# A change to a kernel

A Trainium2 kernel in Tile. Each change is traced through the code before it is run; then its result is given, and at the end why.

## The inputs

From the reference program:

~~~python
D_MODEL = 1024
BATCH = 1
SEQ = 256
DEPTH = 2
EPS = 1e-6
HEAD_DIM = 64
ATTN_Q_HEADS = 8
ATTN_KV_HEADS = 2
ATTN_GROUP = ATTN_Q_HEADS // ATTN_KV_HEADS
ATTN_WIDTH = ATTN_Q_HEADS * HEAD_DIM
KV_WIDTH = ATTN_KV_HEADS * HEAD_DIM
WINDOW = 128
ATTN_BLOCK = WINDOW
ROPE_THETA = 10000.0
SSM_HEADS = 8
SSM_HEAD_DIM = 64
SSM_WIDTH = SSM_HEADS * SSM_HEAD_DIM
SSM_GROUPS = 2
SSM_HEADS_PER_GROUP = SSM_HEADS // SSM_GROUPS
SSM_STATE = 128
CONV_WIDTH = 4
CONV_CH = SSM_WIDTH + 2 * SSM_GROUPS * SSM_STATE
CHUNK = 128
MIX_WIDTH = ATTN_WIDTH + SSM_WIDTH
IN_WIDTH = ATTN_WIDTH + 2 * KV_WIDTH + SSM_WIDTH + CONV_CH + SSM_HEADS
IN_SPLITS = [ATTN_WIDTH,
             ATTN_WIDTH + KV_WIDTH,
             ATTN_WIDTH + 2 * KV_WIDTH,
             ATTN_WIDTH + 2 * KV_WIDTH + SSM_WIDTH,
             ATTN_WIDTH + 2 * KV_WIDTH + SSM_WIDTH + CONV_CH]
FFN_DIM = 2816
N_EXPERTS = 8
TOP_K = 2
EXPERT_DIM = 3584
MOE_BLOCK = 256
N_DENSE = (DEPTH + 1) // 2
~~~

The reference program's inputs, by name, type and shape:

~~~text
x: float32 [1, 256, 1024]
c: float32 [1, 1024]
positions: int32 [1, 256]
ada_w: float32 [2, 1024, 6144]
ada_b: float32 [2, 6144]
norm_mix_g: float32 [2, 1024]
norm_ffn_g: float32 [2, 1024]
w_in: float32 [2, 1024, 2312]
w_out: float32 [2, 1024, 1024]
attn_sinks: float32 [2, 8]
conv_w: float32 [2, 4, 1024]
conv_b: float32 [2, 1024]
dt_bias: float32 [2, 8]
a_log: float32 [2, 8]
d_skip: float32 [2, 8]
ssm_norm_g: float32 [2, 512]
ffn_w_gate: float32 [1, 1024, 2816]
ffn_w_up: float32 [1, 1024, 2816]
ffn_w_down: float32 [1, 2816, 1024]
router_w: float32 [1, 1024, 8]
moe_w_gate: float32 [1, 8, 1024, 3584]
moe_w_up: float32 [1, 8, 1024, 3584]
moe_w_down: float32 [1, 8, 3584, 1024]
final_norm_g: float32 [1024]
~~~

## The kernel

This version passes the check below. Parts that the changes do not touch are left out, as marked.

~~~python
import numpy as np
from contextlib import ExitStack
import concourse.bass as bass
import concourse.tile as tile
from concourse import mybir
F32 = mybir.dt.float32
F32R = mybir.dt.float32r
I32 = mybir.dt.int32
U32 = mybir.dt.uint32
AF = mybir.ActivationFunctionType
OP = mybir.AluOpType
AX = mybir.AxisListType
P = 128
D = 1024
KT = D // P
T = 256
DEPTH = 2
EPS = 1e-6
IN_W = 2312
FFN = 2816
NE = 8
ED = 3584
CAP = P
NEG = -1.0e30
RAW = 2080
RAW_BUFS = 8
SPLIT_BUFS = 5
LOOK = 2
DT_Y = 2
# ... lines 30 to 38 stand in the diff
    left = 2.0 * np.pi
    parts = []
    for bits in (9, 11, 11):
        e = np.floor(np.log2(left))
        q = 2.0 ** (e - bits + 1)
        v = np.floor(left / q) * q
        parts.append(float(v))
        left -= v
    parts.append(float(np.float32(left)))
    return parts
class Weight:
    def __init__(self, parts, nk, width):
        self.parts, self.half, self.width = parts, nk // 2, width
    def _at(self, which, k):
        t = self.parts[k // self.half][which]
        o = (k % self.half) * self.width
        return t[:, o:o + self.width]
    def hi(self, k, a=0, b=None):
# ... lines 57 to 59 left out
class Stream:
    def __init__(self, nc, raw_pool, split_pool, units):
        self.nc, self.raw_pool, self.split_pool, self.units = nc, raw_pool, split_pool, units
        self.loaded = 0
        self.held = 0
        self.spare = []
        self.borrowed = {}
        self.tiles = {}
        self.parts = {}
        self.next = 0
        self.split_to = 0
        self.split_unit = None
        self.split_half = 0
        self.split_count = 0
        self.used_count = 0
    def pump(self):
        while self.loaded < len(self.units):
# ... lines 77 to 88 left out
    def load(self, j, parts):
        base = 0
        loads = self.units[j]["loads"]
        if callable(loads):
            loads = loads()
        for t in parts:
# ... lines 95 to 110 left out
        self.tiles[j] = parts
    def lend(self, limit, parts):
        self.spare.append((limit, parts))
        self.pump()
# ... lines 115 to 122 left out
    def _split(self):
        if self.split_unit is None:
            j = self.split_to
            while j < len(self.units) and self.units[j]["kind"] != "w":
                j += 1
            if j not in self.tiles:
                return False
            self.split_unit, self.split_half = j, 0
            self.parts[j] = []
        nc, j = self.nc, self.split_unit
        h = self.units[j]["n"] // 2
        a = h * self.split_half
        hi = self.split_pool.tile([P, RAW // 2], F32R, name="hi")
        lo = self.split_pool.tile([P, RAW // 2], F32R, name="lo")
        for o, t in self.view(j, a, a + h):
            w = t.shape[-1]
            self.last_hi = nc.scalar.activation(hi[:, o:o + w], t, AF.Copy).ins
            self.last_lo = nc.vector.tensor_tensor(lo[:, o:o + w], t, hi[:, o:o + w].bitcast(F32), op=OP.subtract).ins
        self.parts[j].append((hi, lo))
        self.split_half += 1
        self.split_count += 1
        if self.split_half == 2:
# ... lines 145 to 152 stand in the diff
        u = self.units[j]
        assert u["kind"] == "w" and u["tag"] == tag, (u["tag"], tag)
        self.next += 1
        while j not in self.parts or len(self.parts[j]) < 2:
            assert self._split()
        return Weight(self.parts.pop(j), nk, u["n"] // nk)
    def used(self):
        self.used_count += 1
        self.prime()
    def take_m(self, tag):
        j = self.next
        u = self.units[j]
        assert u["kind"] == "m" and u["tag"] == tag and j in self.tiles, (u["tag"], tag)
        self.next += 1
        return j
# ... lines 168 to 174 left out
    def take_raw(self, tag):
        j = self.next
        u = self.units[j]
        assert u["kind"] == "raw" and u["tag"] == tag, (u["tag"], tag)
        self.next += 1
        return j, self.tiles[j][0]
    def release(self, j):
        if j in self.borrowed:
            self.spare.append(self.borrowed.pop(j))
# ... lines 184 to 186 left out
def trunk(ctx, tc, x, c, positions, ada_w, ada_b, norm_mix_g, norm_ffn_g, w_in, w_out, attn_sinks,
          conv_w, conv_b, dt_bias, a_log, d_skip, ssm_norm_g, ffn_w_gate, ffn_w_up, ffn_w_down,
          router_w, moe_w_gate, moe_w_up, moe_w_down, final_norm_g, inv_freq, out, dbg=None):
    nc = tc.nc
    V, A, G, PE = nc.vector, nc.scalar, nc.gpsimd, nc.tensor
    const = ctx.enter_context(tc.tile_pool(name="const", bufs=1))
    raw_pool = ctx.enter_context(tc.tile_pool(name="raws", bufs=RAW_BUFS))
    split_pool = ctx.enter_context(tc.tile_pool(name="splits", bufs=SPLIT_BUFS))
    act = ctx.enter_context(tc.tile_pool(name="act", bufs=1))
    psum = ctx.enter_context(tc.tile_pool(name="psum", bufs=1, space=bass.MemoryType.PSUM))
    def ps(tag):
        return psum.tile([P, 512], F32, name="ps_" + tag, tag=tag, bufs={"w": 3, "m": 3, "d": 1, "a": 1}[tag])
    def bcast_rows(src, n, off=0):
        return bass.AP(tensor=src.tensor, offset=src.offset + off, ap=[[0, P], [1, n]])
    units = []
    def add_w(tag, loads, n):
        units.append(dict(kind="w", tag=tag, loads=loads, n=n))
    def add_cols(tag, w2d, c0, width):
        for kh in range(2):
            src = w2d[kh * 512:(kh + 1) * 512, c0:c0 + width].rearrange("(k p) f -> p k f", p=P)
            add_w(tag, [(0, 4 * width, src)], 4 * width)
    def add_rows(tag, w2d, r0, nrow):
        src = w2d[r0:r0 + nrow * P, :].rearrange("(k p) f -> p k f", p=P)
        add_w(tag, [(0, nrow * D, src)], nrow * D)
    def add_ada(l, g, k):
        units.append(dict(kind="raw", tag=("ada", l, g, k), n=2048,
# ... lines 213 to 216 left out
    def win_units(l):
        out_ = []
        for tag, c0, width in WIN:
            if width == 256:
                src = w_in[l, :, c0:c0 + width].rearrange("(k p) f -> p k f", p=P)
                out_.append(lambda s=src, t=tag: add_w((t, l), [(0, 8 * 256, s)], 8 * 256))
            else:
                for kh in range(2):
                    src = w_in[l, kh * 512:(kh + 1) * 512, c0:c0 + width].rearrange("(k p) f -> p k f", p=P)
                    out_.append(lambda s=src, t=tag, w=width: add_w((t, l), [(0, 4 * w, s)], 4 * w))
        return out_
    def ffn_units():
        out_ = []
        def add_d(r0):
            src = ffn_w_down[0, r0:r0 + 256, :].rearrange("(k p) f -> p k f", p=P)
            out_.append(lambda s=src: add_w(("d", "ffn"), [(0, 2048, s)], 2048))
        for c0 in range(0, FFN, 256):
            for wt, tag in ((ffn_w_gate[0], "g"), (ffn_w_up[0], "u")):
                src = wt[:, c0:c0 + 256].rearrange("(k p) f -> p k f", p=P)
                out_.append(lambda s=src, t=tag: add_w((t, "ffn"), [(0, 2048, s)], 2048))
            if c0:
                add_d(c0 - 256)
        add_d(FFN - 256)
        return out_
    def add_ada_half(l, part, k2):
        src = ada_w[l, k2 * 2 * P:(k2 + 1) * 2 * P, 4096 + part * D:4096 + (part + 1) * D].rearrange("(k p) f -> p k f", p=P)
        units.append(dict(kind="raw", tag=("adah", l, part, k2), n=2048, loads=[(0, 2048, src)]))
# ... lines 244 to 247 left out
    def add_first(half, k2):
        rows = ada_w[0, k2 * 2 * P:(k2 + 1) * 2 * P, :]
        units.append(dict(kind="raw", tag=("first", half, k2), n=2048, loads=[
            (i * D, (i + 1) * D, rows[:, i * D + half * 512:i * D + half * 512 + 512].rearrange("(k p) f -> p k f", p=P))
# ... lines 252 to 257 left out
    for i, j in enumerate(FIRST):
        win0[j]()
        for k2 in FIRST_FILL.get(i, ()):
            add_first(1, k2)
        for _ in range(FILL[i]):
# ... lines 263 to 273 left out
    for i, f in enumerate(ffn_units()):
        f()
        for _ in range(ada_at[i]):
# ... lines 277 to 284 left out
    kinds = "HLHLHLHL"
    expert_at = {0: 0}
    half = P // 2
    chunks = [(c0, min(1024, ED - c0)) for c0 in range(0, ED, 1024)]
    LAST = len(chunks) - 1
    def add_m(tag, w4d, p, r0, rows, c0, width):
        def loads():
            e = expert_at[p]
            if isinstance(e, int):
                src = w4d[0, e, r0:r0 + rows, c0:c0 + width].rearrange("(k p) f -> p k f", p=P)
            else:
                src = w4d[0, bass.ds(e, 1), r0:r0 + rows, c0:c0 + width].rearrange("e (k p) f -> p (e k) f", p=P)
            return [(0, 2048, src)]
        units.append(dict(kind="w" if kinds[p] == "H" else "m", tag=(tag, p), loads=loads, n=2048))
    def add_down(p, ch):
# ... lines 300 to 316 stand in the diff
    G.iota(jp, pattern=[[1, P]], base=0, channel_multiplier=-1, allow_small_or_imprecise_dtypes=True)
    iota_t = const.tile([P, T], F32)
    G.iota(iota_t, pattern=[[1, T]], base=1, channel_multiplier=0, allow_small_or_imprecise_dtypes=True)
    ident = const.tile([P, P], F32)
    V.tensor_scalar(ident, jp, 0.0, None, op0=OP.is_equal)
    rank_at = const.tile([P, NE], F32)
    G.iota(rank_at, pattern=[[1, NE // 2], [NE // 2, 2]], base=0, channel_multiplier=0, allow_small_or_imprecise_dtypes=True)
    pick8 = const.tile([P, NE], F32)
    V.tensor_reduce(pick8, ident.rearrange("p (i c) -> p c i", i=4)[:, 0:NE, :], axis=AX.X, op=OP.add)
    tri = const.tile([P, P], F32)
    V.tensor_scalar(tri, jp, 0.0, None, op0=OP.is_ge)
    BF = mybir.dt.bfloat16
    before = const.tile([P, P], BF)
    V.tensor_scalar(before, jp, 0.0, None, op0=OP.is_gt)
    masks = act.tile([P, 2, 2 * T], BF, name="masks", tag="masks")
# ... lines 332 to 352 left out
    crow = act.tile([P, D], F32, name="crow", tag="misc")[0:8, 0:P]
    nc.scalar.dma_start(crow, bass.AP(tensor=c.tensor, offset=c.offset, ap=[[P, 8], [1, P]]))
    xtok = act.tile([P, 2, D], F32, name="xtok", tag="A8")
# ... lines 356 to 368 left out
    V.scalar_tensor_tensor(ct, cth, 1.0, ct, op0=OP.add, op1=OP.mult)
    total = act.tile([P, 2], F32, name="total", tag="ftot")
    for b in range(2):
        junk = act.tile([P, D], F32, name="junk", tag="adar")
        started = A.activation(junk, xtok[:, b, :], AF.Square, accum_out=total[:, b:b + 1])
    with tc.issue_after(started.ins):
# ... lines 375 to 382 left out
        for i, t in enumerate((attn_sinks, dt_bias, a_log, d_skip)):
# ... lines 384 to 411 left out
        V.tensor_scalar(half, half, 0.5, None, op0=OP.mult)
# ... lines 413 to 415 left out
    def angles():
# ... lines 417 to 419 left out
        tmp = act.tile([P, 8, 2, 32], F32, name="tmp", tag="rm", bufs=2)
# ... lines 421 to 444 left out
    def first_step(half, k2):
# ... lines 446 to 449 left out
        for k in range(2):
            for i in range(2):
                q = k * 2 + i
                PE.matmul(p[32 * q:32 * q + 32, :], ct[:, k2 * 2 + k:k2 * 2 + k + 1].to_broadcast([P, 32]),
                          t[:, i * D + k * 512:i * D + (k + 1) * 512], start=(k2 == 0), stop=(k2 == 3))
        S.release(j)
        if k2 == 3:
            ada_ps[1] = act.tile([P, D], F32, name="adar", tag="adar")[:, 0:512]
# ... lines 458 to 469 left out
    def ada_late(l, g, k):
        j, t = S.take_raw(("ada", l, g, k))
        if k == 0:
            ada_acc[g] = act.tile([P, 2048], F32, name="adacc", tag=("A8", "B8", "xbc")[g])
# ... lines 474 to 482 left out
    def half_late(l, part, k2):
        j, t = S.take_raw(("adah", l, part, k2))
        if k2 == 0:
            ada_acc[3] = act.tile([P, D], F32, name="adacc", tag="cx")
        acc = ada_acc[3]
        for k in range(2):
            kk = k2 * 2 + k
            tk = t[:, k * D:(k + 1) * D]
# ... lines 491 to 496 left out
        if k2 == 3:
# ... lines 498 to 500 left out
            r = act.tile([P, D], F32, name="adar", tag="adar")
# ... lines 502 to 509 left out
    def ada_out(l, g, p):
        r = act.tile([P, D], F32, name="adar", tag="adar")[:, 0:512]
# ... lines 512 to 518 left out
    def ada_half(l, part, k2):
# ... lines 520 to 523 left out
        for k in range(2):
            kk = k2 * 2 + k
            for i in range(2):
                q = k * 2 + i
                PE.matmul(p[32 * q:32 * q + 32, :], ct[:, kk:kk + 1].to_broadcast([P, 32]),
                          t[:, k * D + i * 512:k * D + (i + 1) * 512], start=(k2 == 0), stop=(k2 == 3))
        S.release(j)
        if k2 == 3:
            r = act.tile([P, D], F32, name="adar", tag="adar")[:, 0:512]
# ... lines 533 to 543 left out
    def rsqrt(ss, scale, n, tag):
# ... lines 545 to 554 left out
        for _ in range(3):
# ... lines 556 to 560 left out
    class Norm:
        def __init__(self, total=None):
            self.p, self.total = None, total
        def add(self, k):
            if self.p is None:
# ... lines 566 to 570 left out
        def rstd(self):
            if self.total is not None:
                return rsqrt(self.total, 1.0 / D, 2, "n")
# ... lines 574 to 578 left out
            return rsqrt(p2[:, 0:2], 1.0 / D, 2, "n")
# ... lines 580 to 595 left out
        hi, lo = h
# ... lines 597 to 608 left out
    def spawn(gen):
        chains.append([gen, 0])
    def tick(n=1):
        for _ in range(n):
            for ch in list(chains):
# ... lines 614 to 616 left out
                try:
                    w_ = next(ch[0])
# ... lines 619 to 621 left out
    def drain():
        while chains:
# ... lines 624 to 629 left out
    def feat_half(l, h, tag, banks, kh, mid=None, late=None):
        hi, lo = h
        w = S.take((tag, l), 4)
        for hf in range(2):
            ks = (2 * hf, 2 * hf + 1)
            if len(banks) == 3:
                for k in ks:
                    kk_ = kh * 4 + k
                    mm3(banks[2][0:8, 0:T], w.hi(k, 512, 520), w.lo(k, 512, 520), hi[:, kk_, :], lo[:, kk_, :],
                        kk_ == 0, kk_ == KT - 1)
            for i in range(4):
                b = banks[i // 2][:, (i % 2) * T:(i % 2 + 1) * T]
# ... lines 642 to 654 left out
    def feat_tile(l, h, tag):
        banks = [ps("w"), ps("w")] + [ps("m")] * (tag == "bc")
        for kh in range(2):
            feat_half(l, h, tag, banks, kh)
        return banks
    def tok_tile(l, h, tag, width):
        hi, lo = h
        bs = [ps("w"), ps("w")]
        nk = 2048 // width
        for kh in range(KT // nk):
            w = S.take((tag, l), nk)
            for hf in range(2):
                for b in range(2):
                    for k in range(hf * nk // 2, (hf + 1) * nk // 2):
                        kk_ = kh * nk + k
                        mm3(bs[b][:, 0:width], hi[:, kk_, b * P:(b + 1) * P], lo[:, kk_, b * P:(b + 1) * P],
# ... lines 671 to 681 left out
    def mixer(l, h, second=None, third=None):
        xbc = act.tile([P, 8, T], F32, name="xbc", tag="xbc")
# ... lines 684 to 693 left out
        qT = xbc[:, 0:4, :]
# ... lines 695 to 707 left out
        def rope(src, nh, b, dst):
            n = nh * 64
            m1 = act.tile([P, 512], F32, name="rm1", tag="rm", bufs=2)
            m2 = act.tile([P, 512], F32, name="rm2", tag="rm", bufs=2)
# ... lines 712 to 739 left out
        def attn_scores(n, hf):
# ... lines 741 to 743 left out
            banks = [ps("m"), ps("m")]
            for bk in banks:
                PE.matmul(bk, identb, (amask2 if n else amask4).rearrange("p a b -> p (a b)"), start=True, stop=False,
                          skip_group_check=True)
            for j in range(nh):
                i = hf * 2 + j if n else j
                for g, bk in enumerate(banks):
# ... lines 751 to 754 left out
            for g, bk in enumerate(banks):
                spawn(attn_unit(n, g, hf, bk))
        def attn_unit(n, g, hf, bk):
# ... lines 758 to 781 left out
            nb = 2 if n else 1
            for kb in range(nb):
# ... lines 784 to 787 left out
            pt = act.tile([P, nb, nh, P], F32, name="pt", tag="pt", bufs=2)
# ... lines 789 to 791 left out
            for j in range(nh):
                o_ = av[64 * (j % 2):64 * (j % 2) + 64, (j // 2) * P:(j // 2 + 1) * P]
                for kb in range(nb):
                    PE.matmul(o_, vtok[:, kb, g * 64:(g + 1) * 64], pt[:, kb, j, :], start=(kb == 0), stop=(kb == nb - 1))
# ... lines 796 to 800 left out
        def q_chain(bsq):
# ... lines 802 to 815 left out
            for i, u in enumerate(units_s):
# ... lines 817 to 827 left out
        def conv(b0, b1, base):
            for i in range(4):
# ... lines 830 to 833 left out
                acc = xbc[:, ci, :]
                A.activation(acc, src, AF.Identity, scale=cw[3], bias=cb)
                for s_ in (1, 2, 3):
                    V.scalar_tensor_tensor(acc[:, s_:], src[:, :T - s_], cw[3 - s_], acc[:, s_:], op0=OP.mult, op1=OP.add)
            yield 1
            for i in range(base, base + 4, 2):
                th = act.tile([P, 512], F32, name="th", tag="rm", bufs=2)
                xv = xbc[:, i:i + 2, :].rearrange("p i t -> p (i t)")
# ... lines 842 to 846 left out
        def wait_for(*keys):
            while not all(k in ready for k in keys):
                yield 1
        def dt_chain(bx):
            v_, e_, u_, s_, q_, _ = (dv[:, i, :] for i in range(6))
# ... lines 852 to 859 left out
            V.scalar_tensor_tensor(u_, v_, -1.0, v_, op0=OP.mult, op1=OP.min)
            A.activation(e_, u_, AF.Exp)
            yield 1
            V.tensor_scalar(u_, e_, 2.0, None, op0=OP.add)
            V.reciprocal(u_, u_)
            V.tensor_tensor(s_, e_, u_, op=OP.mult)
            V.tensor_tensor(u_, s_, s_, op=OP.mult)
            V.tensor_scalar(q_, u_, 1.0 / 17, None, op0=OP.mult)
            for dd in (15, 13, 11, 9, 7, 5, 3):
                V.scalar_tensor_tensor(q_, q_, 1.0 / dd, u_, op0=OP.add, op1=OP.mult)
            V.scalar_tensor_tensor(q_, q_, 1.0, s_, op0=OP.add, op1=OP.mult)
# ... lines 871 to 887 left out
        def bc_chain(b0, b1):
# ... lines 889 to 891 left out
            for ch in range(2):
                for g in range(2):
                    i = ch * 2 + g
                    PE.matmul(cb_ps[:, i * P:(i + 1) * P], xbc[:, 4 + g, ch * P:(ch + 1) * P],
                              xbc[:, 6 + g, ch * P:(ch + 1) * P], start=True, stop=True)
# ... lines 897 to 900 left out
            for g in range(2):
                PE.transpose(bt_ps[:, g * P:(g + 1) * P], xbc[:, 4 + g, 0:P], ident)
# ... lines 903 to 926 left out
        def x_chain(b0, b1):
# ... lines 928 to 931 left out
            for b in range(2):
                p = ps("m")
                for i in range(4):
                    PE.transpose(p[:, i * P:(i + 1) * P], xbc[:, i, b * P:(b + 1) * P], ident)
# ... lines 936 to 949 left out
            for ch in range(2):
# ... lines 951 to 956 left out
                if ch == 1:
                    yoff = ps("m")
                    for g in range(2):
                        PE.matmul(yoff[:, g * 256:(g + 1) * 256], xbc[:, 6 + g, P:T], hp[:, g * 256:(g + 1) * 256],
# ... lines 961 to 963 left out
                if ch == 1:
                    t_ = act.tile([P, 512], F32, name="yo", tag="rm", bufs=2)
# ... lines 966 to 996 left out
        if l == 0:
            S.prime()
# ... lines 999 to 1010 left out
        else:
            S.prime()
# ... lines 1013 to 1030 left out
        mixed.extend((mhi, mlo))
        ready.add("win")
        return mhi, mlo, ready
    def out_proj(l, m, norm, route=None):
        mhi, mlo, ready = m
        banks = [ps("w"), ps("w"), ps("w"), ps("d")]
        for n, kp in enumerate(WO_ORDER):
            while (("mix", kp) if kp < 2 else ("ssm", kp - 2)) not in ready:
                tick()
            if l == 1 and n == 0:
                assert {"y", "k", "qt"} <= ready
                S.lend(first_moe + LIMIT, lambda: [act.tile([P, D], F32, name="slot", tag=t) for t in ("cx", "qr")])
            w = S.take(("wo", l), 2)
            if n == 3 and route:
                route.prepare()
                S.lend(first_moe + LATE_LIMIT, lambda: [act.tile([P, D], F32, name="slot", tag=t) for t in ("misc", "adar")])
                S.lend(first_moe + LIMIT, lambda: [act.tile([P, 2 * D], F32, name="slot", tag="xbc")])
                S.lend(first_moe + SM_LIMIT, lambda: [act.tile([P, 512], F32, name="slot", tag="sm", bufs=4) for _ in range(4)])
            for k in range(2):
                kk_ = 2 * kp + k
                last = n == 3 and k == 1
                for m_ in range(8):
                    b = banks[m_ // 2][:, (m_ % 2) * T:(m_ % 2 + 1) * T]
# ... lines 1054 to 1065 left out
    def ffn(h, fill):
        hi, lo = h
# ... lines 1068 to 1071 left out
        def filler():
            count[0] += 1
            for _ in range(ada_at[count[0] - 1]):
                fill.pop(0)()
        def proj(tag, i):
            b = ps("m")
            w = S.take((tag, "ffn"), 8)
            for hf in range(2):
                for m_ in range(2):
                    for k in range(4 * hf, 4 * hf + 4):
                        mm3(b[:, m_ * T:(m_ + 1) * T], w.hi(k, m_ * P, (m_ + 1) * P), w.lo(k, m_ * P, (m_ + 1) * P),
                            hi[:, k, :], lo[:, k, :], k == 0 and m_ == 0, k == KT - 1)
                S.used()
            filler()
            return b
# ... lines 1087 to 1095 left out
        prev = None
        for i in range(nh):
            g = proj("g", i)
            u = proj("u", i)
            sg = act.tile([P, 512], F32, name="sg", tag="rm", bufs=2)
            A.activation(sg, g, AF.Silu)
            V.tensor_tensor(sg, sg, u, op=OP.mult)
            hh = act.tile([P, 2, T], F32R, name="hh", tag="mt", bufs=2)
            hl = act.tile([P, 2, T], F32R, name="hl", tag="pt", bufs=2)
            sgv = sg.rearrange("p (a b) -> p a b", a=2)
            A.activation(hh, sgv, AF.Copy)
            V.tensor_tensor(hl, sgv, hh.bitcast(F32), op=OP.subtract)
            if prev:
                down(*prev)
            prev = (i, hh, hl)
        down(*prev)
        assert not fill
        return dn
    def overflow(cnt_i, slot, gfull, htok_h, htok_l):
# ... lines 1115 to 1117 left out
        with tc.If(cnt > 0):
            with tc.For_i(0, NE, 1) as e:
                overflow_expert(e, ecol, slot, gfull, htok_h, htok_l)
    def overflow_expert(e, ecol, slot, gfull, htok_h, htok_l):
        sel = act.tile([P, NE], F32, name="osel", tag="osel")
        V.tensor_scalar(sel, iota8, ecol, None, op0=OP.is_equal)
# ... lines 1124 to 1126 left out
        oh = act.tile([P, 2, P], F32, name="ooh", tag="kr")
        for b in range(2):
            V.scalar_tensor_tensor(junk, slot[:, b, :], 1.0, sel, op0=OP.mult, op1=OP.mult, accum_out=so[:, b:b + 1])
            V.tensor_copy(mvo[:, b, 0:1], tok1[:, b:b + 1])
            V.scalar_tensor_tensor(junk, gfull[:, b, :], 1.0, sel, op0=OP.mult, op1=OP.mult, accum_out=mvo[:, b, 1:2])
            V.tensor_scalar(oh[:, b, :], iota_t[:, 0:P], so[:, b:b + 1], None, op0=OP.is_equal)
        V.tensor_scalar(ecol, ecol, 1.0, None, op0=OP.add)
        p_ = ps("m")
        for b in range(2):
            PE.matmul(p_[:, 0:2], oh[:, b, :], mvo[:, b, :], start=(b == 0), stop=(b == 1))
        info = act.tile([P, 2], F32, name="oinfo", tag="oinfo")
        V.tensor_copy(info, p_[:, 0:2])
        xg = act.tile([P, KT, P], F32, name="oxg", tag="xbc")
        for k in range(KT):
            p_ = ps("m")
            n = 0
            for src in (htok_h, htok_l):
                for b in range(2):
                    PE.matmul(p_[:, 0:P], src[:, b, k * P:(k + 1) * P].bitcast(F32), oh[:, b, :], start=(n == 0), stop=(n == 3))
                    n += 1
            V.tensor_copy(xg[:, k, :], p_[:, 0:P])
        def load(w, r0, c0):
            t = act.tile([P, 512], F32, name="ow", tag="sm", bufs=4)
            nc.scalar.dma_start(t, w[0, bass.ds(e, 1), r0:r0 + P, c0:c0 + 512].rearrange("e p f -> p (e f)"))
            return t
        y = (ps("w"), ps("m"))
        for ch in range(7):
            gu = []
            for w in (moe_w_gate, moe_w_up):
# ... lines 1156 to 1158 left out
                gu.append(b)
            sg = act.tile([P, 512], F32, name="osg", tag="mt", bufs=2)
            A.activation(sg, gu[0], AF.Silu)
            V.tensor_tensor(sg, sg, gu[1], op=OP.mult)
            p_ = ps("m")
            for j in range(4):
                PE.transpose(p_[:, j * P:(j + 1) * P], sg[:, j * P:(j + 1) * P], ident)
# ... lines 1166 to 1181 left out
    class Route:
        def __init__(self, amp, norm):
            self.amp, self.norm = amp, norm
        def prepare(self):
            amp, sh = self.amp, mod(1, 3)
            self.diag = [act.tile([P, 4, P], F32, name="diag", tag="mt", bufs=2) for _ in range(2)]
            self.shb = [act.tile([P, 512], F32, name="shb", tag="pt", bufs=2) for _ in range(2)]
# ... lines 1189 to 1213 left out
        def add(self, k):
# ... lines 1215 to 1217 left out
            if k % 4 == 3:
                hf = k // 4
                for b in range(2):
# ... lines 1221 to 1224 left out
                    self.xp.append((hf, b, p_))
    def moe(route):
# ... lines 1227 to 1241 left out
        slot = act.tile([P, 2, NE], F32, name="slot", tag="slot")
# ... lines 1243 to 1255 left out
        V.scalar_tensor_tensor(slot, pp[:, 0:16].rearrange("p (b e) -> p b e", b=2), 1.0, msk, op0=OP.add, op1=OP.mult)
        htok_h = act.tile([P, 2, D], F32R, name="htok_h", tag="A8")
        htok_l = act.tile([P, 2, D], F32R, name="htok_l", tag="B8")
        def token_rows(hf):
            for hf_, b, p_ in route.xp:
# ... lines 1261 to 1263 left out
                t = act.tile([P, 512], F32, name="ht", tag="rm", bufs=2)
# ... lines 1265 to 1267 left out
        def onehot(ps_):
            oh = act.tile([P, 2, 2, P], F32R, name="oh", tag="hp")
            for q, p in enumerate(ps_):
                for b in range(2):
                    col = slot[:, b, 0:1] if p == 0 else pick[:, 0, b, p:p + 1]
                    if kinds[p] == "H":
                        i_ = V.tensor_scalar(oh[:, b, q, :], iota_t[:, 0:P], col, None, op0=OP.is_equal)
                    else:
                        i_ = V.tensor_scalar(oh[:, b, q, :].rearrange("p (c s) -> p c s", c=2),
                                             iota_t[:, None, 0:half].to_broadcast([P, 2, half]), col, None, op0=OP.is_equal)
                    oh_ins[0] = i_.ins
            return oh
# ... lines 1280 to 1282 left out
        oh0 = onehot((0,))
# ... lines 1284 to 1297 left out
        wide = act.tile([P, 4, NE, NE], F32, name="sort", tag="sq", bufs=3)
        at, gt, both = wide[:, 0], wide[:, 1], wide[:, 2:4]
# ... lines 1300 to 1304 left out
        V.tensor_reduce(rank, gt, axis=AX.X, op=OP.add)
        V.tensor_tensor(at, rank[:, None, :].to_broadcast([P, NE, NE]), rank_at[:, :, None].to_broadcast([P, NE, NE]), op=OP.is_equal)
        V.tensor_tensor(gt, at, iota8[:, None, :].to_broadcast([P, NE, NE]), op=OP.mult)
        V.tensor_reduce(who, gt, axis=AX.X, op=OP.add)
# ... lines 1309 to 1313 left out
        for i, src in enumerate((slot, gfull)):
# ... lines 1315 to 1318 left out
        V.tensor_scalar(cap, cap, float(half), None, op0=OP.add)
        V.scalar_tensor_tensor(over, cp[:, 0:8], 0.0, cap, op0=OP.add, op1=OP.subtract)
        late_slot = act.tile([P, 2, NE], F32, name="late_slot", tag="eac")
        V.tensor_tensor(late_slot, slot, cap[:, None, :].to_broadcast([P, 2, NE]), op=OP.subtract)
        V.tensor_scalar(late_slot, late_slot, 0.0, None, op0=OP.max)
        cmax = act.tile([P, 1], F32, name="cmax", tag="cmax")
        V.tensor_reduce(cmax, over, axis=AX.X, op=OP.max)
        V.tensor_scalar(cmax, cmax, 0.0, None, op0=OP.max)
        cnt_i = act.tile([P, 1], I32, name="cnt_i", tag="cnt_i")
        V.tensor_copy(cnt_i, cmax)
        inf = act.tile([P, NE, 2], F32, name="inf", tag="inf")
        after_onehot.close()
        def info(ps_, oh):
            n = len(ps_)
            p_ = ps("m")
            for q, p in enumerate(ps_):
                for b in range(2):
                    PE.matmul(p_[:, q * 2:q * 2 + 2], oh[:, b, q, :].bitcast(F32), mv[:, b, p, :], start=(b == 0), stop=(b == 1))
            V.tensor_copy(inf[:, ps_[0]:ps_[0] + n, :], p_[:, 0:2 * n].rearrange("p (q c) -> p q c", q=n))
        xh = act.tile([P, 2, KT, P], F32R, name="xh", tag="act_hi")
        xl = act.tile([P, KT, half], F32, name="xl", tag="masks")
        def gather_part(ps_, oh, k2):
            n = len(ps_)
            banks = []
            for src in (htok_h, htok_l):
                p_ = ps("m")
                banks.append(p_[:, 0:2 * n * P].rearrange("p (k q s) -> p k q s", k=2, q=n))
                for k in range(2):
                    f = k2 * 2 + k
                    for b in range(2):
                        PE.matmul(p_[:, k * n * P:(k + 1) * n * P], src[:, b, f * P:(f + 1) * P],
                                  oh[:, b, 0:n].rearrange("p q s -> p (q s)"), start=(b == 0), stop=(b == 1))
            ks = slice(k2 * 2, k2 * 2 + 2)
            for q, p in enumerate(ps_):
                if kinds[p] == "L":
                    A.activation(xl[:, ks], banks[0][:, :, q, 0:half], AF.Copy)
                    V.tensor_tensor(xl[:, ks], banks[1][:, :, q, 0:half], xl[:, ks], op=OP.add)
                else:
                    A.activation(xh[:, 0, ks], banks[0][:, :, q], AF.Copy)
# ... lines 1358 to 1364 stand in the diff
            if pend:
                pend.pop(0)()
        def projl(tag, p, width, b):
            nk, wide = 2048 // width, width // 2
            for u in range(KT // nk):
                j = S.take_m((tag, p))
                for k in range(nk):
                    kk_ = u * nk + k
                    for c_ in range(2):
                        o_ = k * width + c_ * wide
                        PE.matmul(b[half * c_:half * (c_ + 1), 0:wide], xl[:, kk_, :],
                                  S.col(j, o_, o_ + wide), start=(kk_ == 0), stop=(kk_ == KT - 1), skip_group_check=True)
                S.release(j)
            step_pend()
        def transpl(sg, width):
            nm = width // 2 // P
            p_ = ps("m")
            for m_ in range(nm):
                PE.transpose(p_[:, m_ * P:(m_ + 1) * P], sg[:, m_ * P:(m_ + 1) * P], ident)
# ... lines 1384 to 1386 left out
        def downl(p, ch, y, ht):
            c0, width = chunks[ch]
            nm = width // 2 // P
            for u in range(width // 256):
                j = S.take_m(("d", p))
                for t_ in range(2):
                    ft = u * 2 + t_
                    for c_ in range(2):
                        PE.matmul(y[half * c_:half * (c_ + 1), :], ht[:, ft % nm, ft // nm, :],
                                  S.col(j, t_ * D + c_ * 512, t_ * D + (c_ + 1) * 512), start=(ch == 0 and ft == 0),
                                  stop=(c0 + (ft + 1) * P == ED), skip_group_check=True)
                S.release(j)
        def proj(tag, p, banks, parts=()):
            parts = list(parts)
            nb = len(banks)
            nk = 4 // nb
            for kh in range(KT // nk):
                w = S.take((tag, p), nk)
                for k in range(nk):
                    kk_ = kh * nk + k
                    if parts and kk_ % 2 == 0:
                        parts.pop(0)()
                    for n, b in enumerate(banks):
                        cols = (n * 512, (n + 1) * 512)
                        mm3(b, xh[:, 0, kk_, :], xh[:, 1, kk_, :], w.hi(k, *cols), w.lo(k, *cols), kk_ == 0, kk_ == KT - 1)
                    if nb == 2 or k % 2:
                        S.used()
            while parts:
                parts.pop(0)()
            step_pend()
        def transp(sgs):
            out_ = []
            for sg in sgs:
                p_ = ps("m")
                for j in range(4):
                    PE.transpose(p_[:, j * P:(j + 1) * P], sg[:, j * P:(j + 1) * P], ident)
# ... lines 1423 to 1429 left out
                out_.append((hh, hl))
            return out_
        def down(p, ch, y, hs):
            for u in range(chunks[ch][1] // 256):
                w = S.take(("d", p), 2)
                for k in range(2):
                    ft = u * 2 + k
                    hh, hl = hs[ft // 4]
                    for n_ in range(2):
                        mm3(y[n_], hh[:, ft % 4, :], hl[:, ft % 4, :], w.hi(k, n_ * 512, (n_ + 1) * 512),
                            w.lo(k, n_ * 512, (n_ + 1) * 512), ch == 0 and ft == 0, chunks[ch][0] + (ft + 1) * P == ED)
                    S.used()
        def combine(e, y):
            gcol = inf[:, e, 1:2]
            yh, yl = [], []
            for y_ in (y if kinds[e] == "H" else y[:1]):
                yh.append(act.tile([P, 512], F32R, name="yh", tag="sm", bufs=4))
                yl.append(act.tile([P, 512], F32R, name="yl", tag="sm", bufs=4))
                A.activation(yh[-1], y_, AF.Copy, scale=gcol)
                V.scalar_tensor_tensor(yl[-1], y_, gcol, yh[-1].bitcast(F32), op0=OP.mult, op1=OP.subtract)
            oht = act.tile([P, T], F32R, name="oht", tag="kr")
            V.tensor_scalar(oht, iota_t, inf[:, e, 0:1], None, op0=OP.is_equal)
            def piece(m2):
                p_ = ps("m")
                for k in range(2):
                    m_ = m2 * 2 + k
                    c0 = m_ % 4 * P
                    i, rows = (m_ // 4, slice(0, P)) if kinds[e] == "H" else (0, slice(m_ // 4 * half, (m_ // 4 + 1) * half))
                    PE.matmul(p_[:, k * T:(k + 1) * T], yh[i][rows, c0:c0 + P], oht[rows], start=True, stop=False)
                    PE.matmul(p_[:, k * T:(k + 1) * T], yl[i][rows, c0:c0 + P], oht[rows], start=False, stop=True)
                for k in range(2):
                    m_ = m2 * 2 + k
                    V.scalar_tensor_tensor(xT[:, m_, :], p_[:, k * T:(k + 1) * T], mod(1, 5)[:, m_:m_ + 1], xT[:, m_, :],
# ... lines 1463 to 1527 stand in the diff
        nc.scalar.dma_start(fgb, bcast_rows(final_norm_g, D))
        for hf in range(2):
            p_ = ps("m")
            for k in range(4):
                kk_ = hf * 4 + k
                PE.matmul(p_[:, k * P:(k + 1) * P], mod(1, 5)[:, kk_:kk_ + 1].to_broadcast([P, P]), ident, start=True, stop=True)
            A.activation(gate[half * hf:half * (hf + 1), :], p_[half * hf:half * (hf + 1), :], AF.Copy)
# ... lines 1535 to 1552 stand in the diff
        ss = act.tile([P, 2, 2], F32, name="fss", tag="gs")
        sq = act.tile([P, D], F32, name="fsq", tag="adar")[:, 0:512]
        t = act.tile([P, 512], F32, name="yt", tag="sm", bufs=4)
        yh = act.tile([P, 2, 512], F32R, name="yhs", tag="qr")[:, 0]
        yl = act.tile([P, 512], F32R, name="yl", tag="rm", bufs=2)
        V.scalar_tensor_tensor(t, y, gcol, gate, op0=OP.mult, op1=OP.mult)
        A.activation(yh, t, AF.Copy)
        V.tensor_tensor(yl, t, yh.bitcast(F32), op=OP.subtract)
        for hf in range(2):
            sl = slice(hf * 512, (hf + 1) * 512)
            rows = slice(half * hf, half * (hf + 1))
            for b in range(2):
                p_ = banks[hf, b]
                for i, w in enumerate((yh, yl)):
                    PE.matmul(p_, oht[rows, b * P:(b + 1) * P], w[rows], start=False, stop=(i == 1), skip_group_check=True)
                A.activation(sq, p_, AF.Square, accum_out=ss[:, b, hf:hf + 1])
                V.tensor_tensor(ot[:, b, sl], p_, fgb[:, sl], op=OP.mult)
        tot = act.tile([P, 2], F32, name="ftot", tag="ftot")
        V.tensor_tensor(tot, ss[:, :, 0], ss[:, :, 1], op=OP.add)
        r = rsqrt(tot, 1.0 / D, 2, "n")
        for b in range(2):
            for hf in range(2):
                sl = slice(hf * 512, (hf + 1) * 512)
                if hf:
                    A.activation(ot[:, b, sl], ot[:, b, sl], AF.Copy, scale=r[:, b:b + 1])
                else:
                    V.tensor_scalar(ot[:, b, sl], ot[:, b, sl], r[:, b:b + 1], None, op0=OP.mult)
                nc.sync.dma_start(out[0, b * P:(b + 1) * P, sl], ot[:, b, sl])
# ... lines 1581 to 1589 left out
    def second():
        first_out(1)
        late_vectors()
        amps.append(make_amp(0, 0, slice(4, KT)))
# ... lines 1594 to 1596 left out
    for n in FILL:
        filler.append(steps[:n])
# ... lines 1599 to 1621 left out
_INS = ["x", "c", "positions", "ada_w", "ada_b", "norm_mix_g", "norm_ffn_g", "w_in", "w_out", "attn_sinks", "conv_w",
        "conv_b", "dt_bias", "a_log", "d_skip", "ssm_norm_g", "ffn_w_gate", "ffn_w_up", "ffn_w_down", "router_w",
        "moe_w_gate", "moe_w_up", "moe_w_down", "final_norm_g"]
def inv_freq_table():
    return (10000.0 ** (-np.arange(0, 64, 2) / 64.0)).astype(np.float32)
def kernel(**inputs):
# ... lines 1628 to 1631 left out
    for name in _INS:
        a = np.ascontiguousarray(inputs[name])
        arrays["in_" + name] = a
        args.append(nc.dram_tensor("in_" + name, a.shape, mybir.dt.from_np(a.dtype), kind="ExternalInput").ap())
    f = inv_freq_table()
    arrays["in_inv_freq"] = f
    args.append(nc.dram_tensor("in_inv_freq", f.shape, mybir.dt.from_np(f.dtype), kind="ExternalInput").ap())
    args.append(nc.dram_tensor("out_0", (1, T, D), F32, kind="ExternalOutput").ap())
# ... lines 1640 to 1643 left out
~~~

## The check

Each version is built for the chip and then run in the instruction-level simulator with its race detector on. The run must end, and the outputs must be finite and agree with the reference within bounds. A version can fail by a data race, a semaphore race, a deadlock, NaN or inf, wrong values, a read of memory that it has not written, or a refusal by the build. The simulator fills memory that was never written with NaN and refuses most reads of bytes that still belong to an earlier tile. Tile gives a tile its slot at its first write; tiles of one tag take their slots in the order in which the code first writes them, while other ready work may be reordered; a deadlock over slots is found when the kernel is built.

## Change 1, to the kernel above

~~~diff
--- before.py
+++ after.py
@@ -30,9 +30,10 @@
 DEC_Y = 1
 ATT_Y = 4
 LATE_I = 1
-SM_LIMIT = 38
-LIMIT = 166
+SM_LIMIT = 72
+LIMIT = 168
 LATE_LIMIT = 330
+ROWS_LIMIT = 326
 LATE_FFN = 33
 TWO_PI = [6.28125, 0.0019340515136718750, 1.25590001e-06, 1.15e-12]
 def two_pi_parts():
@@ -145,8 +146,13 @@
             self.split_unit, self.split_to = None, j + 1
             self.release(j)
         return True
+    def near(self):
+        j = self.split_to if self.split_unit is None else self.split_unit
+        while j < len(self.units) and self.units[j]["kind"] != "w":
+            j += 1
+        return not any(u["kind"] == "m" for u in self.units[self.next + 2:j])
     def prime(self, n=LOOK):
-        while self.split_count < self.used_count + n and self._split():
+        while self.split_count < self.used_count + n and self.near() and self._split():
             pass
     def take(self, tag, nk):
         j = self.next
@@ -300,17 +306,23 @@
         c0, width = chunks[ch]
         for r0 in range(c0, c0 + width, 2 * P):
             add_m("d", moe_w_down, p, r0, 2 * P, 0, D)
+    even = [(q, ch) for ch in range(LAST + 1) for q in range(2)]
+    ahead_by_one = [(0, 0), (0, 1), (1, 0), (0, 2), (1, 1), (0, 3), (1, 2), (1, 3)]
+    items = [(p + q, ch) for p, order in ((0, ahead_by_one), (2, even), (4, even), (6, ahead_by_one)) for q, ch in order]
     first_moe = len(units)
     pend_d = None
-    for p in range(NE):
-        for ch, (c0, width) in enumerate(chunks):
-            rows = 2048 // width * P
-            for wt, tag in ((moe_w_gate, "g"), (moe_w_up, "u")):
-                for r0 in range(0, D, rows):
-                    add_m(tag, wt, p, r0, rows, c0, width)
-            if pend_d is not None:
-                add_down(*pend_d)
-            pend_d = (p, ch)
+    for p, ch in items:
+        if (p, ch) == (4, 0):
+            add_down(*pend_d)
+            pend_d = None
+        c0, width = chunks[ch]
+        rows = 2048 // width * P
+        for wt, tag in ((moe_w_gate, "g"), (moe_w_up, "u")):
+            for r0 in range(0, D, rows):
+                add_m(tag, wt, p, r0, rows, c0, width)
+        if pend_d is not None:
+            add_down(*pend_d)
+        pend_d = (p, ch)
     add_down(*pend_d)
     S = Stream(nc, raw_pool, split_pool, units)
     jp = const.tile([P, P], F32)
@@ -1358,7 +1370,7 @@
                     V.tensor_copy(xh[:, 1, ks], banks[1][:, :, q])
         def gather(ps_, oh):
             return [lambda k2=k2: gather_part(ps_, oh, k2) for k2 in range(4)] + [lambda: info(ps_, oh)]
-        together = [(0,), (1, 2), (3, 4), (5, 6), (7,)]
+        together = {(0, 1): (1,), (1, LAST): (2, 3), (3, LAST): (4, 5), (5, LAST): (6, 7)}
         S.lend(len(units), lambda: [act.tile([P, 2 * D], F32, name="slot", tag="act_lo")])
         pend = []
         def step_pend():
@@ -1463,65 +1475,73 @@
                                            op0=OP.mult, op1=OP.add)
             return [lambda m2=m2: piece(m2) for m2 in range(4)]
         def flip(t):
-            sg_, p, ch, _ = t
+            sg_, p, ch = t
             if kinds[p] == "H":
                 hs = transp(sg_)
                 return lambda y: down(p, ch, y, hs)
             ht = transpl(sg_[0], chunks[ch][1])
             return lambda y: downl(p, ch, y[0], ht)
         prev = None
-        for p in range(NE):
+        y = {}
+        for p, ch in items:
             kind = kinds[p]
-            if p == 4:
+            width = chunks[ch][1]
+            final = (p, ch) == items[-1]
+            if (p, ch) == (4, 0):
+                flip(prev)(y[prev[1]])
+                pend.extend(combine(prev[1], y[prev[1]]))
+                prev = None
+                while pend:
+                    step_pend()
                 overflow(cnt_i, late_slot, gfull, htok_h, htok_l)
                 S.lend(first_moe + LATE_LIMIT, lambda: [act.tile([P, D], F32, name="slot", tag=t) for t in ("cx", "qr")])
-                S.lend(first_moe + LATE_LIMIT, lambda: [act.tile([P, 2 * D], F32, name="slot", tag="xbc")])
-            parts = gather((0,), oh0) if p == 0 else ()
-            for ch, (c0, width) in enumerate(chunks):
-                final = (p, ch) == (NE - 1, LAST)
-                if final:
-                    fin = prefinish(p, inf)
-                nb = width // 512 if kind == "H" else 1
-                g = [ps("w") for _ in range(nb)]
-                if kind == "H":
-                    proj("g", p, g, parts)
-                else:
-                    projl("g", p, width, g[0])
-                parts = ()
-                if prev is not None:
-                    step = flip(prev)
-                u = [ps(t) for t in ("w", "m")[:nb]]
-                if kind == "H":
-                    proj("u", p, u)
-                else:
-                    projl("u", p, width, u[0])
-                ahead = together[p // 2 + 1] if ch == LAST and p % 2 == 0 else None
-                if ahead:
-                    oh = onehot(ahead)
-                wide = 512 if kind == "H" else width // 2
-                sg = []
-                for g_, u_ in zip(g, u):
-                    s_ = act.tile([P, 512], F32, name="sg", tag="rm", bufs=2)
-                    A.activation(s_[:, 0:wide], g_[:, 0:wide], AF.Silu)
-                    V.tensor_tensor(s_[:, 0:wide], s_[:, 0:wide], u_[:, 0:wide], op=OP.mult)
-                    sg.append(s_)
-                if ch == LAST and kind == "L" and p + 1 < NE:
-                    S.prime()
-                now = (sg, p, ch, None)
-                if final:
-                    tail = flip(now)
-                if prev is not None:
-                    step(prev[3])
-                    if prev[2] == LAST:
-                        pend.extend(combine(prev[1], prev[3]))
-                if ch == 0:
-                    y = (ps("d"), ps("a")) if kind == "H" else (ps("d"),)
-                if ahead:
-                    for f in gather(ahead, oh):
-                        f()
-                prev = (sg, p, ch, y)
+                S.lend(first_moe + ROWS_LIMIT, lambda: [act.tile([P, 2 * D], F32, name="slot", tag="xbc")])
+            if final:
+                while pend:
+                    step_pend()
+                fin = prefinish(p, inf)
+            nb = width // 512 if kind == "H" else 1
+            g = [ps("w") for _ in range(nb)]
+            if kind == "H":
+                proj("g", p, g, gather((0,), oh0) if (p, ch) == (0, 0) else ())
+            else:
+                projl("g", p, width, g[0])
+            if prev is not None:
+                step = flip(prev)
+            u = [ps(t) for t in ("w", "m")[:nb]]
+            if kind == "H":
+                proj("u", p, u)
+            else:
+                projl("u", p, width, u[0])
+                S.prime(LOOK + 2)
+            ahead = together.get((p, ch))
+            if ahead:
+                oh = onehot(ahead)
+            wide = 512 if kind == "H" else width // 2
+            sg = []
+            for g_, u_ in zip(g, u):
+                s_ = act.tile([P, 512], F32, name="sg", tag="rm", bufs=2)
+                A.activation(s_[:, 0:wide], g_[:, 0:wide], AF.Silu)
+                V.tensor_tensor(s_[:, 0:wide], s_[:, 0:wide], u_[:, 0:wide], op=OP.mult)
+                sg.append(s_)
+            if final:
+                for b in range(2):
+                    xbank(1, b, fin[3])
+                tail = flip((sg, p, ch))
+            if ahead:
+                for f in gather(ahead, oh):
+                    f()
+            if prev is not None:
+                step(y[prev[1]])
+                if prev[2] == LAST:
+                    while pend:
+                        step_pend()
+                    pend.extend(combine(prev[1], y[prev[1]]))
+            if ch == 0:
+                y[p] = (ps("d"), ps("a")) if kind == "H" else (ps("m"),)
+            prev = (sg, p, ch)
         assert not pend
-        finish(prev[1], prev[3][0], fin, inf, lambda: tail(prev[3]))
+        finish(p, y[p][0], fin, inf, lambda: tail(y[p]))
     def prefinish(e, inf):
         rows = act.tile([P, 2, D], F32, name="rows", tag="xbc")
         gate, fgb = rows[:, 0, 0:512], rows[:, 1]
@@ -1535,18 +1555,16 @@
         oht = act.tile([P, T], F32R, name="oht", tag="kr")
         V.tensor_scalar(oht, iota_t, inf[:, e, 0:1], None, op0=OP.is_equal)
         banks = {}
-        for hf, b in ((0, 0), (0, 1), (1, 0)):
-            banks[hf, b] = ps("w" if hf else "m")
-            xbank(hf, b, banks[hf, b])
+        for b in range(2):
+            xbank(0, b, banks)
         return gate, fgb, oht, banks
-    def xbank(hf, b, p_):
+    def xbank(hf, b, banks):
+        p_ = banks[hf, b] = ps(("da"[b], "w")[hf])
         for k in range(4):
             PE.matmul(p_[:, k * P:(k + 1) * P], xT[:, hf * 4 + k, b * P:(b + 1) * P], ident,
                       start=(k == 0), stop=False, skip_group_check=True)
     def finish(e, y, fin, inf, last_down):
         gate, fgb, oht, banks = fin
-        banks[1, 1] = ps("w")
-        xbank(1, 1, banks[1, 1])
         last_down()
         gcol = inf[:, e, 1:2]
         ot = act.tile([P, 2, D], F32, name="ot", tag="A8")
~~~

### Trace

1. The hunks in order.
- Constants: `SM_LIMIT` 38→72, `LIMIT` 166→168, new `ROWS_LIMIT = 326`. They bound the units that may borrow tags "sm", "cx", "qr", "xbc".
- `near()` gates `prime`; it touches the "hi"/"lo" slots (`SPLIT_BUFS = 5`).
- Unit list: built from `items`, which interleaves pairs of experts; the pending down is flushed before (4,0).
- `together` is keyed by (p, ch) and gathers (1,), (2,3), (4,5), (6,7); it touches "hp", `xh`, `xl`, `inf`, PSUM "m".
- Main loop: `y` becomes a dict; the L accumulator moves from `ps("d")` to `ps("m")`; `S.prime(LOOK + 2)` is added; the gather moves before `step`.
- `prefinish`/`xbank`/`finish`: banks (0,b) go to tags "d", "a", banks (1,b) to "w".

2. Does the order of takes match the unit order? Each item takes g, u, then the previous item's down, as the list adds them. At (4,0) the list runs `add_down(*pend_d)` first and the loop runs `flip(prev)(y[prev[1]])` first. Chunk widths are 1024, 1024, 1024, 512. A wide chunk has 4+4 g/u units and 4 down units; the last has 2+2 and 2. That gives 42 units per expert, and the tags agree.

3. Lend limits. Items 0..6: (0,0) units 0–7; (0,1) 8–15, down 16–19; (1,0) 20–27, down 28–31; (0,2) 32–39, 40–43; (1,1) 44–51, 52–55; (0,3) 56–59, 60–63; (1,2) 64–71, down (0,3) 72–73. `combine(0)` first writes "sm" after unit 73, so 72 is safe. Four experts end at unit 167, so 168 is the overflow point. Of 336 units, the final item (7,3) holds g 326–327, u 328–329, down (7,2) 330–333, and the tail is 334–335. `prefinish` writes "xbc" just before unit 326, matching `ROWS_LIMIT`. The comparison with the limit is in left-out lines.

4. Are `xh` and `xl` overwritten while still needed? Gather (1,) follows (0,1) and writes `xl` before (1,0) reads it. Gather (2,3) follows the projections of (1,3); expert 0's last projection was two items earlier, at (0,3). In `even` order (2,3) precedes (3,3), where (4,5) is gathered; (6,7) is gathered at (5,3) likewise. Down steps read `hs`/`ht`, not `xh`. `inf` columns are disjoint per expert, and `q*2` with n=2 covers `ps_[0]:ps_[0]+2`. No operand is stale.

5. Tags "d" and "a", one slot each. `y[0]` is first written in (1,0) and read by `combine(0)` in (1,2). `y[2]` is first written in (3,0), after that. `y[6]` is read by `combine(6)` in (7,2), and `xbank(0, b, banks)` writes "d", "a" in (7,3). Each holder is released earlier in program order.

6. Tag "m", three slots, now with a long-lived holder. `y[1] = (ps("m"),)` is first written by `downl` during (0,2) and held until `combine(1)` during (2,0). Tile gives the slot at that first write, so two slots remain for everything between. Does any point need three more at once?
- (0,2): `u[1]` is "m", freed by the `sg` multiply; `transpl`'s `p_` is freed by its copy in left-out lines. Peak with `y[1]`: three.
- (1,1): `flip` runs `transp` on two `sg`, two "m" banks, each copied out. Three with `y[1]`.
- (0,3): width 512, nb=1, u is "w".
- (1,3): `gather_part` holds two banks, then the ACT and DVE copies free them; the readers of each bank depend on that bank only, plus `xl` order. The next k2 waits for these copies, which do not wait on later PE work. Three with `y[1]`.
- `piece` takes one bank and frees it with the `xT` update.
- (2,0): `proj("g")` may run a piece (freed), `transpl` of (1,3), `u[1]`, another piece while `u[1]` is live: `y[1]`, `u[1]`, piece make three. The piece needs a slot not held by `u[1]` or `y[1]`; the `transpl` bank is freed by its copy. Four pieces of expert 0 are popped at (0-based) (1,3) g, u and (2,0) g, u.
- `y[1]` frees in (2,0); `y[3]` is first written in (2,1). Only one L accumulator lives at a time.
No cycle shows.

7. The overflow branch needs `y = (ps("w"), ps("m"))` plus a working `p_ = ps("m")`. Before it, `combine(3)` has read `y[3]`, and `while pend` drains the pieces, so no "m" tile crosses the `If`. In that block `pend` may still hold expert 2's pieces: `combine(2)` is issued in (3,3) after its projections, so all four are pending when `combine(3)` runs with no drain before it.

8. That order needs following. At (4,0): `pend.extend(combine(prev[1], y[prev[1]]))` runs `combine(3)` first, and the four pieces of expert 2 are issued only afterwards in `while pend`. `combine(2)` for an H expert allocates `yh`, `yl` twice: four "sm" tiles with `bufs=4`, all slots. It also allocates `oht` under tag "kr" in `act`, one slot. `combine(3)` then writes a new `yh` in "sm" by `A.activation` and `yl` by `V.scalar_tensor_tensor`, and a new `oht` by `V.tensor_scalar`. These need slots freed by expert 2's piece matmuls, which stand later in the code.

9. Is this a cycle? The waiting writes are on ACT and DVE; the releasing readers are PE matmuls. Tile assigns slots at schedule time and may reorder other ready work, so expert 2's pieces can be placed ahead of the stalled writes if nothing pins them behind. The pin would be same-tag first-write order. The pieces write "m" tiles. Earlier "m" first writes are the gather banks, `transp` of (2,3) and `transpl` of (3,3), none dependent on `combine(3)`, which writes no "m" tile itself. Slots: `y[3]` holds one, two are free. Piece 0 takes one; its `xT` update on DVE depends on earlier `xT` updates only, and frees it. Slot release for `oht` needs only the matmuls. All four pieces complete with two slots, then "sm" and "kr" free and `combine(3)` proceeds. The chain has no cycle. Values stay right: each `piece` closure holds its own `yh`, `yl`, `oht`.

10. The final item. `while pend` drains expert 6's pieces before `prefinish` writes `oht` and reads `xT`. Tag "w": g, u, then two xbanks; the second xbank needs g or u freed by the `sg` ops issued before it. `xbank` sets `start=(k == 0)` on disjoint columns, the idiom the Trainium skill's page "PSUM — Partial Sum Buffer" gives for one bank; each bank is its own tile. `downl` writes partition halves 0–63 and 64–127, separate quadrants, each with its own start. `prev[2]` is 2 here, so `assert not pend` holds.

11. Splits. `S.prime(LOOK + 2)` keeps at most 4 halves ahead of use, below 5 slots. `near()` only delays splitting, and `take` splits on demand. Raw-slot handling in `pump` and `release` is left out.

12. Weighing. The limits 72, 168 and 326 match the hand counts, and PSUM "m" peaks at three. The riskiest place is `combine(3)` writing "sm" and "kr" ahead of expert 2's pieces; it closes because those pieces need only the two "m" slots beside `y[3]`, from `p_ = ps("m")` in `piece`. A build deadlock there or in the unseen lending is the main residual risk. The forecast is a pass.

Verdict before the run: it passes the check (chance of passing: 66 in 100).

### Result

The version passed the check.

## Why change 1 passed

A near version deadlocked:

~~~text
DeadlockException: Deadlock detected!
Tile hi_9447 (needed by I-9449, InstActivation from kernel.py::140) is waiting for a slot of tag 'hi' (without tag= or offset=, a tile's tag is its name) of pool 'splits' (bufs=5); all of that tag's slots are held by hi_8630, hi_8640, hi_9415, hi_9425, hi_9437.
Tile ps_m_8728 (needed by I-8700, BassTileConditionalBlock from kernel.py::1127) is waiting for a slot of tag 'm' of pool 'psum' (bufs=3); only 1 of that tag's slots is held (by ps_m_7576), but this control-flow block can't start until as many are free as its body uses.
If the tiles on a line above must be live at the same time, raise bufs= for their tag or give some of them another tag.
[cut]
~~~

From that version to this one:

~~~diff
--- before.py
+++ after.py
@@ -32,5 +32,5 @@
 LATE_I = 1
 SM_LIMIT = 72
-LIMIT = 166
+LIMIT = 168
 LATE_LIMIT = 330
 ROWS_LIMIT = 326
@@ -313,4 +313,7 @@
     pend_d = None
     for p, ch in items:
+        if (p, ch) == (4, 0):
+            add_down(*pend_d)
+            pend_d = None
         c0, width = chunks[ch]
         rows = 2048 // width * P
@@ -1486,4 +1489,7 @@
             final = (p, ch) == items[-1]
             if (p, ch) == (4, 0):
+                flip(prev)(y[prev[1]])
+                pend.extend(combine(prev[1], y[prev[1]]))
+                prev = None
                 while pend:
                     step_pend()
~~~

The riskiest place is `tc.If(cnt > 0)` in `overflow`, now that an L expert accumulates in `(ps("m"),)`. The deciding rule comes from the message: a control-flow block cannot start until as many slots of a tag are free as its body uses.

In the near version, `downl` of (3,3) and `combine(3)` came after `overflow`, so `y[3]`, first written during (2,1), stayed live across the block. The message shows one of three "m" slots held, by `ps_m_7576`, likely `y[3]`, and I-8700 still waiting. The body therefore needs more than the two free slots, and the holder's last readers stand behind the block. The wait of `hi_9447` likely follows from this: five "hi" slots are held and their readers sit behind the same block.

The passing version runs `flip(prev)(y[prev[1]])` and `combine(prev[1], y[prev[1]])` at (4,0), and `while pend` then drains the pieces, so no "m" tile is live at the block. `add_down(*pend_d)` at (4,0) moves the two down units to match those takes.

In the original kernel, expert 3's accumulator also crossed the block, but under tag "d". The printed overflow lines use only "w" and "m". Behaviour on the chip: not run.

The trace in hindsight. Step 7 decided it: "no "m" tile crosses the `If`". It named only `y` and a working `p_` as the block's need; the message implies all three slots.

Step 5 is false in "`y[0]` is first written in (1,0)": `down` of (0,0) runs during (0,1). The conclusion stands, since `combine(0)` still precedes the first write of `y[2]`.

The counts 42, 72–73, 167, 326 and 336 recount correctly.

The result settles, for the build and simulator, the doubt of steps 8 and 9 about `combine(3)` writing "sm" and "kr" ahead of expert 2's pieces, and step 12's doubt about lending. Steps 3, 6 and 11 rested on left-out lines: the limit comparison, the transpose copies, `pump` and `release`.

To carry over. When a long-lived PSUM accumulator moves to a tag that a `tc.If` body also uses, check that its last reader is issued before the block, or that the slots left free cover all that the body uses.
